# A change to a kernel

A Trainium2 kernel in Tile. Each change is traced through the code before it is run; then its result is given, and at the end why.

## The inputs

From the reference program:

~~~python
D_MODEL = 2048
BATCH = 1
SEQ = 512
DEPTH = 1
CHUNK = 64
GDN_HEAD_DIM = 128
GDN_WIDTH = D_MODEL // 2
GDN_HEADS = GDN_WIDTH // GDN_HEAD_DIM
SC_WIDTH = D_MODEL - GDN_WIDTH
GDN_CONV = 4
SC_CONV = 3
FFN_CONV = 3
N_MEM = 256
XATTN_HEADS = 4
XATTN_HEAD_DIM = D_MODEL // XATTN_HEADS
D_FF = ((8 * D_MODEL // 3 + 255) // 256) * 256
N_MIX_IN = 4 * GDN_WIDTH + 2 * GDN_HEADS + 3 * SC_WIDTH
EPS = 1e-6
kernel_name = 'hybrid_gdn_shortconv_memxattn_convffn'
_drawn_inputs = setup_inputs
def setup_inputs(seed: int = 0) -> dict:
    key = jax.random.key(seed)
    ks = jax.random.split(key, 24)
    L, D = DEPTH, D_MODEL
    out_scale = (3 * DEPTH) ** -0.5
    def normal(k, shape, std):
        return jax.random.normal(k, shape, jnp.float32) * std
    def gain(k, shape):
        return 1.0 + normal(k, shape, 0.02)
    dt = jnp.exp(jax.random.uniform(ks[6], (L, GDN_HEADS), jnp.float32,
                                    math.log(1e-3), math.log(1e-1)))
    return {
        'x': normal(ks[0], (BATCH, SEQ, D), 1.0),
        'mem': normal(ks[1], (BATCH, N_MEM, D), 1.0),
        'mix_norm': gain(ks[2], (L, D)),
        'w_mix_in': normal(ks[3], (L, D, N_MIX_IN), D ** -0.5),
        'gdn_conv': normal(ks[4], (L, GDN_CONV, 3 * GDN_WIDTH), GDN_CONV ** -0.5),
        'gdn_a_log': jnp.log(jax.random.uniform(ks[5], (L, GDN_HEADS), jnp.float32, 1.0, 16.0)),
        'gdn_dt_bias': dt + jnp.log(-jnp.expm1(-dt)),
        'gdn_out_norm': gain(ks[7], (L, GDN_HEAD_DIM)),
        'sc_conv': normal(ks[8], (L, SC_CONV, SC_WIDTH), SC_CONV ** -0.5),
        'w_mix_out': normal(ks[9], (L, D, D), D ** -0.5 * out_scale),
        'xattn_norm': gain(ks[10], (L, D)),
        'mem_norm': gain(ks[11], (L, D)),
        'w_xq': normal(ks[12], (L, D, D), D ** -0.5),
        'w_xk': normal(ks[13], (L, D, D), D ** -0.5),
        'w_xv': normal(ks[14], (L, D, D), D ** -0.5),
        'w_xo': normal(ks[15], (L, D, D), D ** -0.5 * out_scale),
        'ffn_norm': gain(ks[16], (L, D)),
        'w_ffn_up': normal(ks[17], (L, D, 2 * D_FF), D ** -0.5),
        'ffn_conv': normal(ks[18], (L, FFN_CONV, 2 * D_FF), FFN_CONV ** -0.5),
        'w_ffn_down': normal(ks[19], (L, D_FF, D), D_FF ** -0.5 * out_scale),
        'final_norm': gain(ks[20], (D,)),
    }
def setup_inputs(seed=0):
    import zlib
    import numpy as np
    out = dict(_drawn_inputs(seed))
    spreads = {}
    factors = {'mix_norm': 3.627,
     'gdn_out_norm': 24.706,
     'xattn_norm': 8.0,
     'mem_norm': 8.0,
     'ffn_norm': 21.286,
     'final_norm': 8.252}
    for name, (base, spread) in spreads.items():
        noise = np.random.default_rng([zlib.crc32(name.encode()), seed]).standard_normal(out[name].shape)
        drawn = base * np.exp(spread * noise) if base else spread * noise
        out[name] = __import__('jax').numpy.asarray(drawn.astype(out[name].dtype))
    for name, factor in factors.items():
        out[name] = (out[name] * factor).astype(out[name].dtype)
    return out
~~~

## The kernel

This version passes the check below. Parts that the changes do not touch are left out, as marked.

~~~python
from contextlib import ExitStack
import numpy as np
import concourse.bass as bass
import concourse.tile as tile
from concourse import mybir
from concourse._compat import with_exitstack
F32 = mybir.dt.float32
F32R = mybir.dt.float32r
AF = mybir.ActivationFunctionType
ALU = mybir.AluOpType
AX = mybir.AxisListType
P = 128
S = 512
D = 2048
KT = D // P
H = 8
# ... lines 17 to 19 left out
DFF = 5632
NF = DFF // P
# ... lines 22 to 26 left out
B = 32
NB = P // B
G = 2
CB = B // G
# ... lines 31 to 38 left out
M_ID, M_U, M_ADDU, M_STRU, M_BLK = range(5)
NMASK = 5
def masks():
# ... lines 42 to 48 left out
    out[:, M_BLK] = row // B == col // B
    return out
def identities():
    out = np.zeros((P // G, G, CB, B), np.float32)
    for c in range(B):
        out[:, c // CB, c % CB, c] = 1.0
    return out.reshape(P, CB * B)
@with_exitstack
def trunk(ctx: ExitStack, tc: tile.TileContext, g):
    nc = tc.nc
    cpool = ctx.enter_context(tc.tile_pool(name="cpool", bufs=1))
    tp = ctx.enter_context(tc.tile_pool(name="tp", bufs=64))
    wp = ctx.enter_context(tc.tile_pool(name="wp", bufs=3))
    sp = ctx.enter_context(tc.tile_pool(name="sp", bufs=2))
    psm = ctx.enter_context(tc.tile_pool(name="psm", bufs=3, space=bass.MemoryType.PSUM))
    psg = ctx.enter_context(tc.tile_pool(name="psg", bufs=5, space=bass.MemoryType.PSUM))
    dpool = ctx.enter_context(tc.tile_pool(name="dpool", bufs=1, space=bass.MemoryType.DRAM))
# ... lines 66 to 68 left out
    nd_d = [dpool.tile([4, 4, NB, B, B], F32, tag=f"nd_d{i}", name=f"nd_d{i}") for i in range(2)]
    xd_d = [dpool.tile([4, 4, NB, B, B], F32, tag=f"xd_d{i}", name=f"xd_d{i}") for i in range(2)]
# ... lines 71 to 73 left out
    y_d = dpool.tile([H, P, S], F32, tag="y_d", name="y_d")
    x2t_d = dpool.tile([4, P, D], F32, tag="x2t_d", name="x2t_d")
    hf_d = dpool.tile([NF // 2, 7, P, S // 2], F32, tag="hf_d", name="hf_d")
    gc_d = dpool.tile([4, H, P], F32, tag="gc_d", name="gc_d")
    uid = [0]
    def nm(s):
        uid[0] += 1
        return f"{s}_{uid[0]}"
    def T(s, dt=F32):
        return tp.tile([P, S], dt, tag="t", name=nm(s))
    def PM(s="pm"):
        return psm.tile([P, S], F32, tag="pm", name=nm(s))
    def PG(s="pg"):
        return psg.tile([P, S], F32, tag="pg", name=nm(s))
    def v4(ap):
        return ap.rearrange("p (j c) -> p j c", j=4)
# ... lines 90 to 102 left out
    def mrep(i):
        return mk[:, i : i + 1, :].broadcast_to([P, 4, P])
# ... lines 105 to 108 left out
    def wpiece(src):
        st = wp.tile([P, 1024], F32, tag="wst", name=nm("wst"), bufs=WST)
# ... lines 111 to 115 left out
        hi = wp.tile([P, 1024], F32R, tag="whi", name=nm("whi"))
        lo = wp.tile([P, 1024], F32R, tag="wlo", name=nm("wlo"))
        nc.scalar.copy(hi, st)
        nc.vector.tensor_tensor(lo, st, f(hi), op=ALU.subtract)
        return hi, lo
    def split(t, s):
        th, tl = T(s + "h", F32R), T(s + "l", F32R)
        nc.scalar.copy(th, t)
        nc.vector.tensor_tensor(tl, t, f(th), op=ALU.subtract)
        return th, tl
    def mm3(ps, wh, wl, xh, xl, first, last):
        nc.tensor.matmul(ps, wh, xh, start=first, stop=False)
        nc.tensor.matmul(ps, wh, xl, start=False, stop=False)
        nc.tensor.matmul(ps, wl, xh, start=False, stop=last)
    def mm2(ps, wh, wl, x, first, last):
        n = x.shape[1] // 2
        nc.tensor.matmul(ps, wh, x, start=first, stop=False, skip_group_check=True)
        nc.tensor.matmul(ps[:, n:], wl, x[:, :n], start=False, stop=last, skip_group_check=True)
    def mm2s(ps, hi, lo, xs, first, last):
        n = xs[0].shape[1] // 2
        for k, x in enumerate(xs):
            nc.tensor.matmul(ps, hi[:, k * P : (k + 1) * P], x, start=first and k == 0, stop=False, skip_group_check=True)
# ... lines 138 to 152 left out
    def weave(chain, wait):
        chains.append([chain, clock[0] + wait, True])
# ... lines 155 to 167 left out
    def piece():
        while order and len(ahead) < 2:
            ahead.append(wpiece(order.pop(0)))
        return ahead.pop(0)
# ... lines 172 to 177 left out
    def rsqrt_begin(ms, ps, scale, bias):
        n = ms.shape[1]
        y, t = (T(s2)[:, :n] if n >= 256 else sp.tile([P, n], F32, tag=f"rs{n}{s2}", name=nm(s2)) for s2 in ("rsy", "rst"))
        nc.scalar.activation(y, ps, AF.Ln, scale=scale, bias=bias)
        nc.scalar.activation(y, y, AF.Exp, scale=-0.5)
# ... lines 183 to 203 left out
    def add_squares(acc, x, first):
        if first:
# ... lines 206 to 215 left out
    def mem_parts(i):
        for k in range(2):
            mw = T("mw", F32R)
            sl = slice(k * NMEM, (k + 1) * NMEM)
            c = col(C_MEMN + 2 * i + k)
            nc.scalar.activation(mw[:, :NMEM], m2s[i][:, sl], AF.Identity, scale=c)
            nc.vector.scalar_tensor_tensor(mw[:, NMEM:], m2s[i][:, sl], c, f(mw)[:, :NMEM], op0=ALU.mult, op1=ALU.subtract)
            mws.append(mw)
    early, eraw = {}, {}
    def early_load(i, q, c0=0, c1=1024):
        if c0 == 0:
            eraw[q, i] = wp.tile([P, 1024], F32, tag="wst", name=nm("wst"), bufs=WST)
# ... lines 228 to 232 left out
    for _ in range(WARM):
        nc.tensor.matmul(v4(warm), onesr, onesr.unsqueeze(1).broadcast_to([P, 4, P]), start=True, stop=True)
    with tc.manual_schedule(engines={mybir.EngineType.Activation, mybir.EngineType.DVE, mybir.EngineType.SP}):
# ... lines 236 to 253 left out
        nc.scalar.activation(na, col(C_ALOG, 8), AF.Exp)
# ... lines 255 to 258 left out
    def mem_cols():
        psr = PG("psrm")
        for mt in range(2):
            for k in range(2):
                c = slice(k * NMEM + mt * P, k * NMEM + (mt + 1) * P)
# ... lines 264 to 275 left out
    def mem_halves(t):
        th = T("kth", F32R)
        nc.scalar.copy(th[:, :NMEM], t)
        nc.vector.tensor_tensor(th[:, NMEM:], t, f(th)[:, :NMEM], op=ALU.subtract)
# ... lines 280 to 282 left out
    def values(w, then, beside):
        srcs = [w[r, i] for r in range(2, KT) for i in range(2)]
        out, sums, halves_ = [], [], []
        ps = [PG("psk") for _ in range(2)]
        for i in range(2):
            for k in range(8):
                for q in range(2):
                    hi, lo = early[q, 2 * i + k // 4]
                    c = slice(k % 4 * P, (k % 4 + 1) * P)
                    mm2(ps[q], hi[:, c], lo[:, c], mws[8 * i + k], i == 0 and k == 0, i == 1 and k == 7)
        sums += ps
        def finish():
            due = halves_.pop(0) if halves_ else None
            if sums:
                halves_.append(mem_sum(sums.pop(0), False))
            if due is not None:
                out.append(mem_halves(due))
        for j in range(len(srcs)):
# ... lines 301 to 311 left out
            mm2s(ps, *ready.pop(0), mws[8 * i : 8 * i + 8], i == 0, i == 1)
            if i == 1:
                sums.append(ps)
        while sums or halves_:
# ... lines 316 to 329 left out
        nc.vector.tensor_tensor(xacc, xacc, sq, op=ALU.add)
    def mem_squares(i):
        sq = T("sq")
        nc.scalar.activation(sq, m2s[i], AF.Square)
        nc.gpsimd.dma_start(macc, sq, accum_op=ALU.add)
    HK = KT // 2
    S2 = S // 2
    LO, HI = slice(0, S2), slice(S2, S)
    def norm_x(n):
        i = n // 2 + n % 2 * HK
        nc.vector.scalar_tensor_tensor(xts[i], xts[i], col(C_MIXN + i), r0[0], op0=ALU.mult, op1=ALU.mult)
    folds = [(hd, ng, q) for hd in range(XH) for ng in range(4) for q in range(2)]
    fold_w = []
    def fold_pieces(n):
        while len(fold_w) < min(n, len(folds)):
            fold_w.append(wpiece(g["w_xo"][folds[len(fold_w)]]))
    NG = 2 * H
    wba = T("wba").rearrange("p (k n) -> p k n", k=KT)
    nc.vector.memset(wba, 0.0)
    def beside_values(j):
        if j < 6:
            load_x(2 if j else 6)
        elif j == 6:
            nc.sync.dma_start(wba[:, :, 0:NG], g["w_ba"])
        elif j == 20:
            nc.sync.dma_start(mk, g["masks"])
        if 0 < j <= 8:
            squares(2 * j - 2)
# ... lines 358 to 370 stand in the diff
    ident = mk[:, M_ID, :]
    psba = PM("psba")
    def gate_rows(m):
        for n, k in enumerate((2 * m, 2 * m + HK, 2 * m + 1, 2 * m + 1 + HK)):
            nc.tensor.matmul(psba[n * B : (n + 1) * B], wba[:, k], xts[k], start=m == 0, stop=m == 3, skip_group_check=True)
    tt = nc.vector.tensor_tensor
    tbs, uss = [], []
    def open_pool(kept, name, bufs, **more):
        stack = ctx.enter_context(ExitStack())
        kept[:] = [stack, stack.enter_context(tc.tile_pool(name=nm(name), bufs=bufs, **more))]
    def TB(s, dt=F32):
        return tbs[1].tile([P, S], dt, tag="tb", name=nm(s))
    def US(t):
        return uss[1].tile([P, 1024], F32, tag="us", name=nm(t))
    xop = {}
    def operands():
        for r in (1, 2, 3, 4, 5, 6, 7):
            xop[r] = []
    def beside(t):
        o = T("xo", F32R)
        nc.scalar.copy(o[:, LO], t)
        tt(o[:, HI], t, f(o)[:, LO], op=ALU.subtract)
        return o
    def up_prepare(xa, xb):
        xop[1].append(beside(xa[:, LO]))
        xop[2].append(beside(xb[:, LO]))
        xop[3].append(beside(xb[:, HI]))
        tc_, td = TB("tc"), TB("td")
        tt(tc_[:, LO], xa[:, HI], xa[:, LO], op=ALU.subtract)
        tt(tc_[:, HI], xb[:, HI], tc_[:, LO], op=ALU.subtract)
        tt(td[:, LO], xa[:, HI], xb[:, HI], op=ALU.subtract)
        tt(td[:, HI], xb[:, LO], tc_[:, HI], op=ALU.subtract)
        for t, left, right in ((tc_, 5, 6), (td, 7, 4)):
            xop[left].append(beside(t[:, LO]))
            xop[right].append(beside(t[:, HI]))
    def raw(src):
        t = wp.tile([P, 1024], F32, tag="wst", name=nm("wst"), bufs=WST)
        nc.sync.dma_start(t, src)
        return t
    def wsplit(t):
        hi = wp.tile([P, 1024], F32R, tag="whi", name=nm("whi"))
        lo = wp.tile([P, 1024], F32R, tag="wlo", name=nm("wlo"))
        nc.scalar.copy(hi, t)
        tt(lo, t, f(hi), op=ALU.subtract)
        return hi, lo
    def pair_loads(blocks, pos):
        w11, w12, w21, w22 = blocks
        buf = US if pos else lambda t: wp.tile([P, 1024], F32, tag="wst", name=nm(t), bufs=WST)
        s1 = buf("s1")
        if pos == 1:
            nc.gpsimd.dma_start(s1, w21)
        else:
            nc.sync.dma_start(s1, w21)
            nc.gpsimd.dma_start(s1, w22, accum_op=ALU.add)
        a11, a22, a12 = raw(w11), raw(w22), raw(w12)
        if pos == 1:
            return a11, a12, a22, s1, s1
        s3 = buf("s3")
        nc.scalar.activation(s3, a11, AF.Identity, scale=-1.0)
        nc.gpsimd.dma_start(s3, w21, accum_op=ALU.add)
        return a11, a12, a22, s1, s3
    def begin_parts(first):
        a11, a12, a22, s1, s3 = first
        first += [wsplit(a11), wsplit(a12)]
        tt(a11, s1, a11, op=ALU.subtract)
        tt(a12, a12, a11, op=ALU.subtract)
    def begin_products(first):
        px, py = PG("px"), PM("py")
        def some(ps, w, r, low, k0, k1):
            dst, src = (ps[:, HI], LO) if low else (ps, slice(0, S))
            for k in range(k0, k1):
                nc.tensor.matmul(dst, w[low][:, k * P : (k + 1) * P], xop[r][k][:, src], start=low == 0 and k == 0, stop=low == 1 and k == HK - 1, skip_group_check=True)
        bx, by = (px, first[5], 1), (py, first[6], 2)
        for args, low, k0 in ((bx, 0, 0), (bx, 1, 0), (by, 0, 0), (bx, 0, HK - 1), (bx, 1, HK - 1), (by, 1, 0), (by, 0, HK - 1), (by, 1, HK - 1)):
            some(*args, low, k0, HK if k0 else HK - 1)
        first += [px, py]
    def product(ps, w, r, first):
        mm2s(ps, *w, xop[r], first, True)
    def together(t):
        tt(t[:, LO], t[:, LO], t[:, HI], op=ALU.add)
    def quad_left(pos, blocks, first, *between):
        if pos:
            a11, a12, a22, s1, s3 = pair_loads(blocks, pos)
            w1 = wsplit(a11)
            px = PG("px")
            product(px, w1, 1, True)
        else:
            a11, a12, a22, s1, s3, w1, w2, px, py = first
        ga = T("ga")
        nc.scalar.copy(ga, px)
        if pos:
            w2 = wsplit(a12)
            py = PM("py")
            product(py, w2, 2, True)
        between[0]()
        tt(ga, py, ga, op=ALU.add)
        together(ga)
# ... lines 468 to 475 stand in the diff
        else:
            s2 = a11
        product(px, wsplit(s2), 6, False)
        gb = T("gb")
        nc.scalar.copy(gb, px)
        between[2]()
        pz = PG("pz")
        product(pz, wsplit(s1), 5, True)
        ub = T("ub")
# ... lines 485 to 494 stand in the diff
            tt(a12, a12, s2, op=ALU.subtract)
        product(pz, wsplit(a12), 3, False)
        tt(gb, pz, gb, op=ALU.add)
        if whole:
            tt(ga[:, HI], gb[:, LO], gb[:, HI], op=ALU.add)
        else:
            together(gb)
        product(px, wsplit(a22), 4, False)
        ua = T("ua")
        nc.scalar.copy(ua[:, HI], px[:, HI])
        tt(ua[:, LO], px[:, LO], ua[:, HI], op=ALU.add)
        if whole:
            tt(ua[:, HI], ub[:, LO], ub[:, HI], op=ALU.add)
        return ga, gb, ua, ub
    def nothing():
        pass
    quads = []
    for i in range(0, 8, 2):
        quads += [(40 + i, 48 + i, "ch", i), (41 + i, 49 + i, "ch", i + 1), (32 + i, 33 + i, "b", i)]
    for h in range(H):
        quads += [(4 * h, 4 * h + 1, "qk", h), (4 * h + 2, 4 * h + 3, "vz", h)]
    def mix_blocks(pos):
        ta, tb_ = quads[pos][:2]
        return [g["w_mix"][t, q] for t in (ta, tb_) for q in range(2)]
    operands()
    open_pool(tbs, "tb", 8)
    ready_at = (0, 1, 3, 5, 7, 8, 10, 12)
    with tc.manual_schedule(engines={mybir.EngineType.PE}):
        for step in range(4 * XH):
            hd, ng = divmod(step, 4)
            fold_pieces(2 * step + 2)
            if step in (5, 7):
                norm_x(step + 7)
                norm_x(step + 8)
# ... lines 529 to 535 left out
            elif step == 14:
                norm_end(begun, rmem[:, 0])
            if step == 4 * XH - 2:
                fold_pieces(2 * step + 4)
                first = list(pair_loads(mix_blocks(0), 0))
            pss = [PG("psmo") for _ in range(2)]
            for q in range(2):
                hi, lo = fold_w[2 * step + q]
                for mt in range(2):
                    for k in range(2):
# ... lines 546 to 548 left out
                        msl = slice(mt * P, (mt + 1) * P)
                        wsl = slice(k * S, (k + 1) * S)
# ... lines 551 to 553 left out
            if step == 4 * XH - 1:
                begin_parts(first)
            for mt in range(2):
                mt_t = TB("mo")
                nc.scalar.activation(mt_t, pss[mt], AF.Identity, scale=rmc[:, mt : mt + 1])
                nc.scalar.dma_start(mo_d[2 * hd + mt][:, ng * S : (ng + 1) * S], mt_t)
        begin_products(first)
# ... lines 561 to 566 left out
    def gates(ps):
        rows = T("rows")
        nc.scalar.copy(rows, ps)
        yield 0, 1.5
        pst = PG("psbt")
        for j in range(4):
            nc.tensor.transpose(v4(pst)[:, j], v4(rows)[:, j], ident)
        bat = cpool.tile([P, 4, 2 * H], F32, tag="bat", name="bat")
        nc.vector.tensor_reduce(bat, v4(pst).rearrange("p j (q n) -> p j n q", n=B)[:, :, : 2 * H], axis=AX.X, op=ALU.add)
        nc.scalar.activation(beta, bat[:, :, 0:8], AF.Exp, scale=-1.0)
# ... lines 577 to 580 left out
        nc.scalar.activation(tmp1, tmp1, AF.Exp, scale=-1.0)
        nc.scalar.activation(tmp1, tmp1, AF.Ln, bias=1.0)
        nc.vector.scalar_tensor_tensor(gr, gr, 0.0, tmp1, op0=ALU.max, op1=ALU.add)
        nc.vector.scalar_tensor_tensor(gr, gr, -1.0, rep4(na), op0=ALU.mult, op1=ALU.mult)
        yield 0.9, 8.0
# ... lines 586 to 591 left out
        nc.vector.tensor_tensor(kd, gl, gc, op=ALU.subtract)
        nc.scalar.activation(kd, kd, AF.Exp)
        nc.scalar.activation(egl, gl, AF.Exp)
        yield 0.9, 1.5
# ... lines 596 to 600 left out
    def conv(ps, acc, c, taps):
        nc.scalar.activation(acc, ps, AF.Identity, scale=col(c + taps - 1))
        for i in range(1, taps):
            nc.vector.scalar_tensor_tensor(acc[:, i:], ps[:, : S - i], col(c + taps - 1 - i), acc[:, i:], op0=ALU.mult, op1=ALU.add)
    def silu2(src, c):
        acc = T("cv")
        conv(src, acc, c, 4)
        nc.scalar.activation(src, acc, AF.Tanh, scale=0.5)
# ... lines 609 to 613 left out
    def left_tail(kind, i, a, b):
        if kind == "qk":
            keep(0, i, silu2(a, C_GCONV + i * 4))
        elif kind == "vz":
            keep(2, i, silu2(a, C_GCONV + (16 + i) * 4))
        elif kind == "b":
            tt(a, a, sc_y[i], op=ALU.mult)
            nc.scalar.dma_start(ysc_d[i], a)
    def right_tail(kind, i, a, b):
        if kind == "qk":
            keep(1, i, silu2(b, C_GCONV + (8 + i) * 4))
        elif kind == "vz":
            th = T("th")
            nc.scalar.activation(th, b, AF.Tanh, scale=0.5)
            nc.vector.scalar_tensor_tensor(b, th, 1.0, b, op0=ALU.add, op1=ALU.mult)
            keep(3, i, b)
        elif kind == "b":
            tt(b, b, sc_y[i + 1], op=ALU.mult)
            nc.scalar.dma_start(ysc_d[i + 1], b)
        else:
            tt(a, a, b, op=ALU.mult)
            y = sc_y[i] = cpool.tile([P, S], F32, tag="xacc" if i % 2 else "macc", name=nm("ysc"))
            c = C_SCONV + 3 * i
            nc.scalar.activation(y, a, AF.Identity, scale=col(c + 2))
# ... lines 638 to 641 left out
    def run_tails():
        while tails:
            right_tail(*tails.pop())
# ... lines 645 to 653 left out
    def some_parts():
        for i in range(KT // 4):
            mem_parts(i)
    for pos, (_, _, kind, i) in enumerate(quads):
        if pos == 1:
            tbs[0].close()
            open_pool(uss, "us", 4, reuse_waits="tile")
        last = pos == len(quads) - 1
        left = quad_left(pos, mix_blocks(pos) if pos else None, first, nothing, tails_and_mem if last else run_tails, nothing, some_parts if last else nothing)
        ga, _, ua, _ = quad_right(pos, left, True)
        if last:
            for n in range(KT // 4, KT // 2):
                mem_parts(n)
        left_tail(kind, i, ga, ua)
        tails.append((kind, i, ga, ua))
        if pos > 1:
            next(gate_steps, None)
    run_tails()
    uss[0].close()
    dstack = ctx.enter_context(ExitStack())
    dq = dstack.enter_context(tc.tile_pool(name="dq", bufs=8))
    def DQ(s):
        return dq.tile([P, S], F32, tag="dq", name=nm(s))
    def four(ps, lhs, rhs):
        for n in range(4):
            nc.tensor.matmul(v4(ps)[:, n], v4(lhs)[:, n], v4(rhs)[:, n], start=True, stop=True)
    def turn4(ps, t):
# ... lines 681 to 687 stand in the diff
        return d
    def load_decay(hb, j):
        gb = T("gb")
        nc.sync.dma_start(v4(gb), gc_d[j, 4 * hb : 4 * hb + 4, :].unsqueeze(0).broadcast_to([P, 4, P]))
        return gb
    def prepare_chunk(hb, j):
        i = hb, j
        H4 = slice(4 * hb, 4 * hb + 4)
        gb, k, q = load_decay(hb, j), load4("k", 1, hb, j), load4("q", 0, hb, j)
        yield 0, 9.0
        dt = at[i] = DQ("dt")
        for n in range(4):
            nc.vector.scalar_tensor_tensor(v4(dt)[:, n], v4(gb)[:, n], gc[:, j, 4 * hb + n : 4 * hb + n + 1], mk[:, M_ADDU, :], op0=ALU.subtract, op1=ALU.add)
        nc.scalar.activation(dt, dt, AF.Exp)
        pst, psk = PG("pskt"), PG("pskk")
# ... lines 703 to 709 stand in the diff
        nc.vector.tensor_scalar(ss, ss, 4.0 * EPS, None, op0=ALU.add)
        bk[i] = sp.tile([P, 4], F32, tag="bk", name=nm("bk"), bufs=8)
        nc.vector.reciprocal(bk[i], ss)
        nc.vector.tensor_tensor(bk[i], bk[i], beta[:, j, H4], op=ALU.mult)
# ... lines 714 to 722 stand in the diff
        yield 0, 1.5
        psq = PG("pskq")
# ... lines 725 to 740 stand in the diff
            src = nd_d[hb][:, :, :, i * B // 2 : (i + 1) * B // 2, :].rearrange("j n b r c -> (j n b) (r c)")
            nc.sync.dma_start(t, src.unsqueeze(1).broadcast_to([P // G, G, B * B // 2]))
            ab.append(t.rearrange("p (r c) -> p r c", c=B))
        xb = T("xb")
        nc.sync.dma_start(xb, g["idb"])
        x = xb.rearrange("p (c r) -> p c r", c=CB)
        tm = T("tm")
        yield 0, 10.0, 0
        for m in range(B - 1):
            r, n = B - 1 - m, min(m + 1, CB)
            t = tm[:, : r * n].rearrange("p (c i) -> p c i", c=n)
            am = ab[m // (B // 2)][:, m % (B // 2), m + 1 :].unsqueeze(1).broadcast_to([P, n, r])
            nc.vector.tensor_tensor(t, am, x[:, :n, m : m + 1].broadcast_to([P, n, r]), op=ALU.mult)
# ... lines 754 to 760 stand in the diff
        yield 0, 0, 0
    def solve(hb, j):
        i = hb, j
        v = vv[i] = load4("v", 2, hb, j)
        xd = T("xd")[:, : 4 * B].rearrange("p (j r) -> p j r", j=4)
        nc.sync.dma_start(xd, xd_d[hb][j].rearrange("n b c r -> (b c) n r"))
        yield 0, 5.0, 0
        pt[i] = T("pt")
        p_ = v4(pt[i])
        blk = mk[:, M_BLK, :].rearrange("p (b c) -> p b c", c=B).unsqueeze(1).broadcast_to([P, 4, NB, B])
        nc.vector.tensor_tensor(p_.rearrange("p j (b c) -> p j b c", c=B), xd.unsqueeze(2).broadcast_to([P, 4, NB, B]), blk, op=ALU.mult)
        yield 0, 8.0
        psa = PG("psa")
        turn4(psa, pt[i])
        bt = T("bt")
        nc.scalar.copy(bt, psa)
        psv = PG("psvt")
        turn4(psv, v)
        nc.vector.tensor_tensor(v4(v), v4(psv), bc(nk[i], P), op=ALU.mult)
        yield 1.0, 8.0
        gb, k, q = load_decay(hb, j), load4("k", 1, hb, j), load4("q", 0, hb, j)
        for s in (32, 64):
            pairs = [(slice(2 * a * s, (2 * a + 1) * s), slice((2 * a + 1) * s, (2 * a + 2) * s)) for a in range(P // (2 * s))]
            ps1 = PG("ps1")
            ww = T("ww")
            for ev, od in pairs:
                for n in range(4):
                    nc.tensor.matmul(v4(ps1)[od, n, ev], v4(nt[i])[ev, n, od], v4(bt)[ev, n, ev], start=True, stop=True)
            for ev, od in pairs:
                nc.scalar.copy(v4(ww)[od, :, ev], v4(ps1)[od, :, ev])
            yield 0.5, 4.0
            ps2 = PG("ps2")
            for ev, od in pairs:
                for n in range(4):
                    nc.tensor.matmul(v4(ps2)[ev, n, od], v4(ww)[od, n, ev], p_[od, n, od], start=True, stop=True)
            if s == 32:
                ev, od = pairs[0]
                for n in range(4):
                    nc.tensor.matmul(v4(ps2)[od, n, ev], p_[od, n, od], v4(ww)[od, n, ev], start=True, stop=True)
                nc.vector.tensor_tensor(v4(bt)[od, :, ev], v4(bt)[od, :, ev], v4(ps2)[od, :, ev], op=ALU.subtract)
            for ev, od in pairs:
                nc.vector.tensor_tensor(p_[ev, :, od], p_[ev, :, od], v4(ps2)[ev, :, od], op=ALU.subtract)
            yield (0.7, 4.0) if s == 32 else (0.7, 1.0, 0)
        nc.scalar.activation(gb, gb, AF.Exp)
# ... lines 805 to 807 left out
        solved[i] = True
        yield 0, 0, 0
    def recur(hb):
        st = None
        H4 = slice(4 * hb, 4 * hb + 4)
        for j in range(4):
            i = hb, j
            while i not in solved:
                yield 0, 1.0
            r = vv[i]
            if j:
                pr = PG("pr")
                four(pr, ke[i], st)
                nc.vector.tensor_tensor(r, r, pr, op=ALU.subtract)
                yield 0.9, 4.0
            pv = PG("pv")
            four(pv, pt[i], r)
            vn = T("vn")
            nc.vector.tensor_tensor(v4(vn), v4(pv), bc(bk[i], P), op=ALU.mult)
            if 0 < j < 3:
                sn = T("st")
                nc.vector.tensor_tensor(v4(sn), v4(st), bc(egl[:, j, H4], P), op=ALU.mult)
            yield 0.9, 2.5
            pso = PG("pso")
            for n in range(4):
                if j:
                    nc.tensor.matmul(v4(pso)[:, n], v4(st)[:, n], v4(qd[i])[:, n], start=True, stop=False)
                nc.tensor.matmul(v4(pso)[:, n], v4(vn)[:, n], v4(at[i])[:, n], start=j == 0, stop=True)
            if j < 3:
                pss = PG("pss")
                four(pss, kx[i], vn)
                if j:
                    nc.vector.tensor_tensor(sn, sn, pss, op=ALU.add)
                else:
                    sn = T("st")
                    nc.vector.tensor_copy(sn, pss)
                st = sn
            weave(scaled(hb, j, pso), 2.0)
            yield 2.5, 3.0
    def scaled(hb, j, pso):
        q = qq[hb, j]
        s1, o = T("s1"), T("so")
        nc.scalar.activation(s1, pso, AF.Square)
# ... lines 851 to 857 stand in the diff
        psn = PG("psn")
# ... lines 859 to 877 stand in the diff
        return t
    def out_row(n, xs):
        ps = PM("psx1")
        hi, lo = piece()
        for k in range(8):
            mm3(ps, hi[:, k * P : (k + 1) * P], lo[:, k * P : (k + 1) * P], *xs[k], k == 0, k == 7)
            place(0.69)
        return ps
    kts = []
    for n in range(KT):
        ps = PM("psk")
        for i in range(2):
            hi, lo = piece()
            for k in range(8):
                nc.tensor.matmul(ps, hi[:, k * P : (k + 1) * P], mws[8 * i + k], start=i == 0 and k == 0, stop=False, skip_group_check=True)
                place(0.23)
            for k in range(8):
                nc.tensor.matmul(ps[:, NMEM:], lo[:, k * P : (k + 1) * P], mws[8 * i + k][:, :NMEM], start=False, stop=i == 1 and k == 7, skip_group_check=True)
                place(0.12)
        kts.append(mem_out(ps))
    yp, yl = [], []
    for i in range(KT):
        if 8 <= i < 12:
            yl += [loaded(ysc_d[2 * (i - 8) + n]) for n in range(2)]
        if 9 <= i < 13:
            yp += [split(yl[2 * (i - 9) + n], "yp") for n in range(2)]
        for q in range(2):
            hi, lo = piece()
            ps = PM("pswk")
            for hh in range(2):
                dst = ps[:, hh * NMEM : (hh + 1) * NMEM]
                for k in range(4):
                    c = slice(hh * S + k * P, hh * S + (k + 1) * P)
# ... lines 911 to 918 left out
            nc.scalar.activation(wk, ps, AF.Identity, scale=col(C_XN + i))
# ... lines 920 to 930 left out
    yp = [split(loaded(y_d[h]), "yp") for h in range(H)]
# ... lines 932 to 953 left out
    def turn():
        while probs:
            j, gq, pr = probs.pop(0)
            pt4 = PG("ppt")
            for a in range(4):
                nc.tensor.transpose(v4(pt4)[:, a], v4(pr)[:, a], ident)
            for a in range(4):
                dst = slice(j * P, (j + 1) * P)
                nc.scalar.copy(pth[4 * gq + a][:, dst], v4(pt4)[:, a])
                nc.vector.tensor_tensor(ptl[4 * gq + a][:, dst], v4(pt4)[:, a], f(pth[4 * gq + a])[:, dst], op=ALU.subtract)
    for half in range(2):
        for gq in range(2):
            pss = [(PG if gq else PM)("pss") for _ in range(2)]
            for kp in range(KT // 2):
# ... lines 968 to 970 left out
                for tq in range(2):
                    tsl = slice((2 * half + tq) * P, (2 * half + tq + 1) * P)
                    for k in range(2):
                        kk = 2 * kp + k
                        xh, xl = x1p[kk]
                        wsl = slice(k * S, (k + 1) * S)
# ... lines 977 to 981 left out
            for tq in range(2):
                j = 2 * half + tq
                s3 = pss[tq].rearrange("p (h m) -> p h m", h=2)
                mx = sp.tile([P, 2], F32, tag="mx", name=nm("mx"))
                nc.vector.tensor_reduce(mx, s3, axis=AX.X, op=ALU.max)
# ... lines 987 to 989 left out
                sm = sp.tile([P, 2], F32, tag="sm", name=nm("sm"))
                for hh in range(2):
                    nc.scalar.activation(p3[:, hh], s3[:, hh], AF.Exp, bias=mx[:, hh : hh + 1], scale=rs1[:, j : j + 1], accum_out=sm[:, hh : hh + 1])
# ... lines 993 to 1011 left out
    KD = NF // 2
    up_order = [pos // 2 + pos % 2 * KD for pos in range(NF)]
    def up_blocks(pos):
        i = up_order[pos]
        return [g["w_up"][q] for q in ((i, 0), (i, 1), (NF + i, 0), (NF + i, 1))]
    turned = []
    def turn_rest():
        if turned:
            n, x1 = turned.pop()
            psT = PG("psxt")
            for j in range(4):
                nc.tensor.transpose(v4(psT)[:, j], v4(x1)[:, j], ident)
            x2t = cpool.tile([P, S], F32, tag="macc", name=nm("x2t"))
            nc.scalar.copy(x2t, psT)
            nc.scalar.dma_start(x2t_d[:, :, n * P : (n + 1) * P].rearrange("j p c -> p j c"), v4(x2t))
# ... lines 1027 to 1035 left out
    with tc.manual_schedule(engines={mybir.EngineType.PE}):
# ... lines 1037 to 1039 left out
        for idx in range(KT):
# ... lines 1041 to 1044 left out
            if idx == KT - 2:
                first = list(pair_loads(up_blocks(0), 0))
            if idx > 1:
                out_proj(0)
            turn_rest()
            out_proj(1, idx)
            if idx == KT - 1:
                begin_parts(first)
# ... lines 1053 to 1057 left out
            nc.scalar.activation(xs, x1, AF.Identity, scale=col(C_FFNN + n))
# ... lines 1059 to 1061 left out
        begin_products(first)
    A11, NS2, A12 = 2, 3, 5
    phases = ((0, 2), (2, 4), (4, 6), (6, 7))
    slots = [(ph, k, j) for ph in range(3) for k in range(KD) for j in range(2)] + [(3, k, 0) for k in range(KD)]
    store, sums, pieces, fac, fraw, held = {}, {}, {}, {}, {}, {}
# ... lines 1067 to 1082 left out
    def sum_parts(ts):
        hi = wp.tile([P, 1024], F32R, tag="whi", name=nm("whi"))
        lo = wp.tile([P, 1024], F32R, tag="wlo", name=nm("wlo"))
# ... lines 1086 to 1088 left out
        for i, t in enumerate(ts):
            sl = slice(i * n, (i + 1) * n)
            tt(lo[:, sl], t, f(hi)[:, sl], op=ALU.subtract)
        return hi, lo
    def prepare(i):
        if i >= len(slots) or i in sums:
# ... lines 1095 to 1099 left out
        elif ph == 0:
            t = block(0, 1, k)
            store[k] = halves(US("store")) if k >= KD - 4 else [T("store") for _ in range(2)]
            for dst, x, y in zip(store[k], halves(t), halves(held[0])):
                tt(dst, x, y, op=ALU.subtract)
            ts = store[k]
        elif ph == 1 and j == 0:
            held[0] = block(0, 0, k)
            ts = [held[0]]
        elif ph == 1:
            for dst, y in zip(store[k], halves(held[0])):
                tt(dst, dst, y, op=ALU.subtract)
            ts = store[k]
        elif ph == 2 and j == 0:
            ts = [block(1, 0, k)]
        elif ph == 3 and k % 2 == 0:
# ... lines 1116 to 1123 left out
        sums[i] = ts
    def make(i):
        prepare(i)
        prepare(i + 1)
        if i < len(slots) and i not in pieces:
            pieces[i] = sum_parts(sums.pop(i))
    def add_block():
        if adding:
            k = adding.pop(0)
# ... lines 1133 to 1135 left out
    def unit_conv(u, t):
        cv = T("ucv")
        cc = C_FCONV + 3 * t
        nc.scalar.activation(cv, u, AF.Identity, scale=col(cc + 2))
# ... lines 1140 to 1152 left out
    def up_half(pos, uu, gate):
        i, k = up_order[pos], pos // 2
        cv = unit_conv(uu, NF + i)
        if pos % 2 == 0:
            h1[:] = [cpool.tile([P, S], F32, tag="macc", name=nm("h1"))]
# ... lines 1158 to 1160 left out
        tt(gate, gate, cv, op=ALU.mult)
# ... lines 1162 to 1164 left out
    def unit_sums(pos, gate, n):
        k = pos // 2
        a, b = h1[0], gate
        if n == 0:
            s21 = cpool.tile([P, 2, NMEM], F32, tag="rmem", name=nm("s21"))
            s43 = cpool.tile([P, S], F32, tag="xacc", name=nm("s43"))
            sums4[:] = [s21, s43]
            tt(s21[:, 1], a[:, HI], b[:, HI], op=ALU.add)
            tt(s21[:, 0], a[:, LO], s21[:, 1], op=ALU.subtract)
            return
        s21, s43 = sums4
        tt(s43[:, HI], a[:, HI], a[:, LO], op=ALU.subtract)
        tt(s43[:, LO], b[:, LO], s21[:, 0], op=ALU.add)
        nc.scalar.dma_start(hf_d[k, 3:5].rearrange("f p s -> p f s"), s21)
        nc.scalar.dma_start(hf_d[k, 0:2].rearrange("f p s -> p f s"), s43.rearrange("p (f s) -> p f s", f=2))
        nc.scalar.dma_start(hf_d[k, 5:7].rearrange("f p s -> p f s"), b.rearrange("p (f s) -> p f s", f=2))
    held_up = []
    def run_held():
        if held_up:
            pos, ua, ub, gate = held_up.pop()
            if isinstance(gate, tuple):
                gate = gate_half(up_order[pos], normed(*gate, "ug"))
            up_half(pos, normed(ua, ub, "uu"), gate)
    def first_units():
        for k in range(5):
            fac_load(0, k)
    def norm_rest():
        r2[0] = norm_end(r2[0])
    def norm_rows():
        if not r2:
            r2.append(norm_begin([acc2]))
    for i in range(NF):
# ... lines 1197 to 1203 stand in the diff
            held_up.append((i, ua, ub, gate))
            continue
        a12, a22, s2, s3, px, pz, ga, gb, ub = left
        with tc.manual_schedule(engines={mybir.EngineType.Activation, mybir.EngineType.DVE}):
            product(px, wsplit(s3), 7, False)
            tt(a12, a12, s2, op=ALU.subtract)
            product(pz, wsplit(a12), 3, False)
            w4 = wsplit(a22)
            fac_split(0, 0)
            tt(ub, px, ub, op=ALU.add)
            product(px, w4, 4, False)
            make(0)
            tt(gb, pz, gb, op=ALU.add)
            make(1)
            ua = T("ua")
            nc.scalar.copy(ua, px)
            fac_split(0, 1)
    tail = []
    def gate_sum():
        together(gb)
        tail.append(normed(ga, gb, "ug"))
    def up_sum():
        together(ua)
        together(ub)
        tail.append(normed(ua, ub, "uu"))
    def conv_step(c, a=0):
        if not a:
            cv = T("ucv")
            tail.append(cv)
            nc.scalar.activation(cv, tail[-2], AF.Identity, scale=col(c + 2))
# ... lines 1234 to 1238 left out
    last_i = up_order[NF - 1]
    sums2 = []
    later = [gate_sum, lambda: conv_step(C_FCONV + 3 * last_i), lambda: conv_step(C_FCONV + 3 * last_i, 2), gated, up_sum,
             lambda: conv_step(C_FCONV + 3 * (NF + last_i)), lambda: conv_step(C_FCONV + 3 * (NF + last_i), 2),
             lambda: tt(tail[1], tail[1], tail[3], op=ALU.mult)]
    later += [lambda n=n: unit_sums(NF - 1, tail[1], n) for n in range(2)]
# ... lines 1245 to 1250 left out
    def rows(bs, w, xs, off, first, last, only=None):
        hi, lo = w
        xh, xl = xs
        for b in range(4) if only is None else (only,):
            t, ns = b // 2, b % 2
            c = slice(off + t * P, off + (t + 1) * P)
            n = slice(ns * S, (ns + 1) * S)
            mm3_(bs[b], xh[:, c], xl[:, c], hi[:, n], lo[:, n], first, last)
    def mm3_(ps, xh, xl, wh, wl, first, last):
        nc.tensor.matmul(ps, xh, wh, start=first, stop=False)
# ... lines 1261 to 1264 left out
    def square(dst, ss, m):
        nc.scalar.activation(PG("sq"), dst, AF.Square, accum_out=ss[:, m : m + 1])
    def total(ss, n):
        tot, ms, y = (sp.tile([P, n], F32, tag=f"fa{n}{s2}", name=nm(s2)) for s2 in ("tot", "ms2", "fy"))
        nc.vector.tensor_reduce(tot, ss.rearrange("p (j m) -> p j m", j=n), axis=AX.X, op=ALU.add)
        nc.scalar.activation(y, tot, AF.Sqrt, scale=1.0 / D, bias=cst[:, 0:1])
        nc.vector.tensor_scalar(ms, tot, 1.0 / D, EPS, op0=ALU.mult, op1=ALU.add)
        return ms, y
    def refined(ms, y):
        t = sp.tile([P, ms.shape[1]], F32, tag=f"fa{ms.shape[1]}ft", name=nm("ft"))
# ... lines 1275 to 1279 left out
    def factor(ss, n):
        return refined(*total(ss, n))
# ... lines 1282 to 1285 left out
    with tc.manual_schedule(engines={mybir.EngineType.Activation, mybir.EngineType.DVE, mybir.EngineType.Pool, mybir.EngineType.PE}):
        for i, (ph, k, j) in enumerate(slots):
# ... lines 1288 to 1300 left out
            if later and k > 0:
                later.pop(0)()
# ... lines 1303 to 1306 left out
            rows(bs[j], pieces.pop(i), fac[fkey(ph, k)], (k % 2 if ph == 3 else 1 - j if ph == 2 else j) * S2, k == 0, k == KD - 1)
# ... lines 1308 to 1313 left out
            elif ph == 0:
# ... lines 1315 to 1319 left out
            elif ph == 1 and j == 0:
# ... lines 1321 to 1323 left out
            elif ph == 1:
# ... lines 1325 to 1332 left out
            elif ph == 2 and j == 0:
                for q in range(4):
                    tt(c11[q], c11[q], bs[0][q], op=ALU.add)
            elif ph == 2:
                ss01 = sp.tile([P, 8], F32, tag="ss01", name="ss01")
                ss23 = sp.tile([P, 8], F32, tag="ss23", name="ss23")
# ... lines 1339 to 1362 left out
        def last_scaled(q, r, queue):
            o = T("o")
            nc.scalar.activation(o, u2[q], AF.Identity, scale=r)
# ... lines 1366 to 1385 left out
def kernel(**inputs):
# ... lines 1387 to 1399 left out
    w_mix = tiles(np.concatenate(order, axis=1))
# ... lines 1401 to 1404 left out
    cols = np.concatenate(
        [vec(a["mix_norm"][0]), vec(a["xattn_norm"][0]), vec(a["mem_norm"][0]), vec(a["ffn_norm"][0]), vec(a["final_norm"]),
         taps(a["gdn_conv"][0]), taps(a["sc_conv"][0]), taps(a["ffn_conv"][0]), vec(a["gdn_out_norm"][0]),
         np.broadcast_to(a["gdn_a_log"][0], (P, H)), np.broadcast_to(a["gdn_dt_bias"][0], (P, H))], axis=1)
    arrays = {
# ... lines 1410 to 1422 left out
        "w_dn": np.ascontiguousarray(a["w_ffn_down"][0].reshape(NF, P, 2, 1024).transpose(0, 2, 1, 3)),
# ... lines 1424 to 1433 left out
~~~

## The check

Each version is built for the chip and then run in the instruction-level simulator with its race detector on. The run must end, and the outputs must be finite and agree with the reference within bounds. A version can fail by a data race, a semaphore race, a deadlock, NaN or inf, wrong values, a read of memory that it has not written, or a refusal by the build. The simulator fills memory that was never written with NaN and refuses most reads of bytes that still belong to an earlier tile. Tile gives a tile its slot at its first write; tiles of one tag take their slots in the order in which the code first writes them, while other ready work may be reordered; a deadlock over slots is found when the kernel is built.

## Change 1, to the kernel above

~~~diff
--- before.py
+++ after.py
@@ -358,13 +358,13 @@
             squares(2 * j - 1)
         elif 8 < j < 16:
             mem_squares(j - 8)
-        if j == 10:
+        if j == 12:
             r0.append(norm_begin([xacc]))
-        elif j == 12:
+        elif j == 14:
             r0[0] = norm_end(r0[0])
-        elif j > 12 and j < 25:
-            norm_x(j - 13)
-        elif j == 25:
+        elif 14 < j < 27:
+            norm_x(j - 15)
+        elif j == 27:
             mem_cols()
     with tc.manual_schedule(engines={mybir.EngineType.PE, mybir.EngineType.SP, mybir.EngineType.Activation, mybir.EngineType.DVE}):
         vts = values(g["w_xv"], fold_pieces, beside_values)
@@ -468,8 +468,9 @@
         between[1]()
         if pos == 1:
             s1 = US("s1")
-            tt(s1, s3, a22, op=ALU.add)
-            tt(s3, s3, a11, op=ALU.subtract)
+            with tc.issue_after(behind[0].ins):
+                tt(s1, s3, a22, op=ALU.add)
+                tt(s3, s3, a11, op=ALU.subtract)
         if pos:
             s2 = US("s2")
             tt(s2, s1, a11, op=ALU.subtract)
@@ -485,10 +486,11 @@
         nc.scalar.copy(ub, pz)
         between[3]()
         return a12, a22, s2, s3, px, pz, ga, gb, ub
+    behind = []
     def quad_right(pos, left, whole):
         a12, a22, s2, s3, px, pz, ga, gb, ub = left
         product(px, wsplit(s3), 7, False)
-        tt(ub, px, ub, op=ALU.add)
+        behind[:] = [tt(ub, px, ub, op=ALU.add)]
         if not whole:
             together(ub)
         if pos:
@@ -681,7 +683,7 @@
         for n in range(4):
             nc.tensor.transpose(v4(ps)[:, n], v4(t)[:, n], ident)
     kx, nt, at, bk, nk, pt, vv, ke, qd, qq = ({} for _ in range(10))
-    prepared, solved = [0, 0], {}
+    prepared, solved, sums = [0, 0], {}, {}
     def load4(s2, t, hb, j):
         d = T(s2)
         nc.sync.dma_start(v4(d), qkvz_d[t, 4 * hb : 4 * hb + 4, :, j * P : (j + 1) * P].rearrange("h p c -> p h c"))
@@ -703,7 +705,9 @@
         turn4(pst, k)
         four(psk, k, k)
         yield 1.4, 2.5, 0
-        ss = sp.tile([P, 4], F32, tag="ss", name=nm("ss"), bufs=3)
+        if j == 0:
+            sums[hb] = sp.tile([P, 16], F32, tag="ss", name=nm("ss"))
+        ss = sums[hb][:, 4 * j : 4 * j + 4]
         junk = T("junk")
         for n in range(4):
             nc.scalar.activation(v4(junk)[:, n], v4(pst)[:, n], AF.Square, accum_out=ss[:, n : n + 1])
@@ -714,9 +718,6 @@
         kx[i] = T("kx")
         nc.vector.tensor_tensor(v4(kx[i]), v4(pst), bc(kd[:, j, H4], P), op=ALU.mult)
         yield 0, 1.5, 0
-        nk[i] = sp.tile([P, 4], F32, tag="nk", name=nm("nk"), bufs=8)
-        nc.scalar.activation(nk[i], ss, AF.Ln, scale=0.25)
-        nc.scalar.activation(nk[i], nk[i], AF.Exp, scale=0.5)
         nt[i] = T("nt")
         for n in range(4):
             nc.vector.scalar_tensor_tensor(v4(nt[i])[:, n], v4(psk)[:, n], bk[i][:, n : n + 1], v4(dt)[:, n], op0=ALU.mult, op1=ALU.mult)
@@ -725,16 +726,19 @@
         four(psq, k, q)
         yield 0.9, 1.5, 0
         nc.vector.tensor_tensor(dt, psq, dt, op=ALU.mult)
-        nd = T("nd")
-        nc.vector.tensor_tensor(v4(nd), v4(nt[i]), mrep(M_BLK), op=ALU.mult)
-        ndc = T("ndc")[:, : 4 * B].rearrange("p (j c) -> p j c", j=4)
-        nc.vector.tensor_reduce(ndc, v4(nd).rearrange("p j (b c) -> p j c b", c=B), axis=AX.X, op=ALU.add)
-        nc.sync.dma_start(nd_d[hb][j].rearrange("n b r c -> (b r) n c"), ndc)
+        for b in range(NB):
+            d = slice(b * B, (b + 1) * B)
+            nc.gpsimd.dma_start(nd_d[hb][j][:, b].rearrange("n r c -> r n c"), v4(nt[i])[d, :, d])
         prepared[hb] += 1
         yield 0, 0, 0
     def invert(hb):
         while prepared[hb] < 4:
             yield 0, 1.0, 0
+        n16 = sp.tile([P, 16], F32, tag="nk", name=nm("nk"))
+        nc.scalar.activation(n16, sums[hb], AF.Ln, scale=0.25)
+        nc.scalar.activation(n16, n16, AF.Exp, scale=0.5)
+        for j in range(4):
+            nk[hb, j] = n16[:, 4 * j : 4 * j + 4]
         ab = []
         for i in range(2):
             t = T("ab")
@@ -754,7 +758,7 @@
             nc.vector.tensor_tensor(x[:, :n, m + 1 :], x[:, :n, m + 1 :], t, op=ALU.subtract)
             if m % 2:
                 yield 0, 2.75, 0
-        nc.sync.dma_start(xd_d[hb].rearrange("j n b (g c) r -> (j n b g) c r", g=G), x)
+        nc.gpsimd.dma_start(xd_d[hb].rearrange("j n b (g c) r -> (j n b g) c r", g=G), x)
         for j in range(4):
             weave(solve(hb, j), 4.0 + 8.0 * j)
         weave(recur(hb), 30.0)
@@ -851,7 +855,6 @@
         nc.scalar.activation(o, pso, AF.Identity, scale=hgain)
         nc.scalar.activation(q, q, AF.Square, scale=0.128)
         nc.gpsimd.tensor_tensor(s1, s1, q, op=ALU.add)
-        z = load4("z", 3, hb, j)
         yield 0, 4.0, 0
         sh, sl = split(s1, "sn")
         yield 0, 6.0
@@ -859,19 +862,27 @@
         nc.tensor.matmul(psn, onesr, sh, start=True, stop=False)
         nc.tensor.matmul(psn, onesr, sl, start=False, stop=True)
         nc.scalar.activation(s1, psn, AF.Ln, bias=cst[:, 1:2], scale=1.0 / P)
-        nc.scalar.activation(s1, s1, AF.Exp, scale=-0.5)
-        yield 0.5, 2.5, 0
-        nc.vector.tensor_tensor(o, o, s1, op=ALU.mult)
-        nc.gpsimd.tensor_tensor(o, o, z, op=ALU.mult)
-        nc.sync.dma_start(y_d[4 * hb : 4 * hb + 4, :, j * P : (j + 1) * P].rearrange("h p c -> p h c"), v4(o))
+        kept.setdefault(hb, []).append((s1, o))
+        yield 0.5, 1.0, 0
+        if j < 3:
+            return
+        for n in range(4):
+            s1, o = kept[hb][n]
+            z = load4("z", 3, hb, n)
+            nc.scalar.activation(s1, s1, AF.Exp, scale=-0.5)
+            nc.vector.tensor_tensor(o, o, s1, op=ALU.mult)
+            yield 0, 1.2, 0
+            nc.gpsimd.tensor_tensor(o, o, z, op=ALU.mult)
+            nc.gpsimd.dma_start(y_d[4 * hb : 4 * hb + 4, :, n * P : (n + 1) * P].rearrange("h p c -> p h c"), v4(o))
         yield 0, 0
+    kept = {}
     order += [g["w_xk"][n, i] for n in range(KT) for i in range(2)]
     order += [g["w_xq"][i, q] for i in range(KT) for q in range(2)]
     order += [g["w_mo"][n, 1] for n in range(KT)]
     for hb in range(2):
         for j in range(4):
-            weave(prepare_chunk(hb, j), 4.0 + 10.0 * j + hb * 60.0)
-        weave(invert(hb), 20.0 + hb * 65.0)
+            weave(prepare_chunk(hb, j), 4.0 + 10.0 * j + hb * 75.0)
+        weave(invert(hb), 20.0 + hb * 80.0)
     def loaded(src):
         t = T("yg")
         nc.sync.dma_start(t, src)
@@ -1197,7 +1208,7 @@
         if i == 1:
             tbs[0].close()
             open_pool(uss, "us", 4, reuse_waits="tile")
-        left = quad_left(i, up_blocks(i) if i else None, first, norm_rest if i == 1 else turn_rest, run_held, first_units if i == NF - 1 else nothing, norm_rows)
+        left = quad_left(i, up_blocks(i) if i else None, first, norm_rest if i == 1 else turn_rest, nothing if i == 1 else run_held, first_units if i == NF - 1 else nothing, run_held if i == 1 else norm_rows)
         if i < NF - 1:
             ga, gb, ua, ub = quad_right(i, left, False)
             gate = gate_half(up_order[i], normed(ga, gb, "ug")) if i else (ga, gb)
~~~

### Trace

1. The hunks in order.
- a. `beside_values`: `norm_begin` moves to j=12, `norm_end` to 14, `norm_x` to 15..26, `mem_cols` to 27.
- b. `quad_left`, pos 1: the two `tt` on `s1`, `s3` go inside `tc.issue_after(behind[0].ins)`.
- c. `quad_right`: `behind` keeps the add into `ub`.
- d. New dict `sums`.
- e. `ss` becomes a 4-column slice of one `[P,16]` tile per `hb`; tag "ss", `bufs` 3 to the pool's 2.
- f. The `nk` Ln/Exp leave `prepare_chunk`.
- g. `nd`, `ndc` go; four gpsimd DMAs write `nd_d` from `nt[i]`.
- h. `invert` makes `n16`, tag "nk", `bufs` 8 to 2.
- i. The `xd_d` store moves to gpsimd.
- j. `scaled`: Exp, multiplies, `z` load and `y_d` store are deferred to the j=3 chain; tag "t" tiles live longer.
- k. Weave waits for hb=1 grow.
- l. FFN loop, i=1: `run_held` moves from `between[1]` to `between[3]`.

2. Hunk a. `srcs` has (16−2)·2 = 28 entries, so j runs 0..27. Does j=27 occur? It is the last trip; the call to `beside` sits in lines left out. `14 < j < 27` gives n = 0..11, the same twelve as 13..24 gave. `r0[0]` is finished at j=14, before `norm_x(0)` at j=15. `squares` ends at j=8, before j=12. `mem_squares` ends at j=15, before `mem_cols` at 27. Steps 5 and 7 supply n = 12..15, so all sixteen tiles are normed once.

3. Hunks b, c. `behind = []` is bound in `trunk` before any call. In the mixer loop `quad_right(0, ...)` fills it before `quad_left(1)`; the FFN loop does likewise at i=0, since 0 < NF−1. All three instructions are on VectorE, and the edge points from later code to earlier code. It agrees with program order and closes no cycle.

4. Hunks d, e. Does `sums` collide? `values` has its own local `sums`. The later `store, sums, ... = {}` rebinds it in the down projection, after the out-projection has consumed `y_d`. Tag "ss" has two tiles, hb 0 and 1, for two slots. `weave` waits are 4, 14, 24, 34, so chain j=0 reaches the allocation before j=1 slices it. Columns 0:4, 4:8, 8:12, 12:16 are written by `accum_out` at n=0..3, then shifted in place by `4.0 * EPS`.

5. Hunks f, h. `n16` reads all sixteen columns only after `prepared[hb] == 4`, so each has its writer. `nk[hb, j]` is set before `weave(solve(...))`, and `solve` reads `bc(nk[i], P)`. Two tiles, two slots. The arithmetic, exp(0.5·ln(0.25·ss)), is unchanged. The ScalarE neighbours are ordinary tracked activations; the removed block carried only data waits.

6. Hunk g, addresses. `nd_d[hb][j]` is `[n, b, r, c]`; `[:, b]` rearranged gives `[r=32, n=4, c=32]`. The source `v4(nt[i])[d, :, d]` is partitions 32b..32b+31, four heads, columns 32b..32b+31: `[32,4,32]`. For b=0 that is rows 0..31, columns 0..31; for b=3, 96..127 both ways. Partitions come from dim 0, both sides are fp32, and the four destinations are disjoint.

7. Hunk g, values. The old path was `nt * M_BLK` summed over b, and `M_BLK` is `row // B == col // B`, so it selected exactly the diagonal block. The DMA copies the same numbers. Could the unmasked diagonal or lower part matter? The old mask kept it too, and `am` reads only columns `m + 1 :` of row m. `dt` is overwritten after `nt` is formed, and the DMA reads `nt`, which the printed lines do not rewrite. All four b and four j are issued before `prepared` reaches 4, so the `ab` loads find `nd_d[hb]` fully written.

8. Ordering across queues. The Trainium skill, "DMA: Bandwidth & Descriptors", states that a DMA reading what another wrote needs the first one's completion semaphore, whatever the queue. `nd_d`, `xd_d` and `y_d` are `dpool` tiles, so the sync-queue readers get that wait from the tile dependency. Descriptor counts: 128 runs of 128 bytes per `nd_d` DMA; `xd_d` is 128 partitions of 16·32 contiguous floats; `y_d` is 512 runs of 512 bytes. All are plain copies without transpose, and none touches PSUM, so gpsimd may issue them.

9. Hunk j, order. `recur` weaves `scaled(hb, j)` once per trip, each with identical yields up to the append, so `kept[hb]` fills as j = 0,1,2,3. When j=3 passes its append, the list holds four entries. `kept = {}` is bound before the chains run; the `kept` of `open_pool` is a parameter. Trip n=0 takes Exp(−0.5·ln), multiplies `o`, multiplies by `z` of chunk 0 and stores columns 0:128. Trip n=3 stores 384:512 with `z` of chunk 3. `psn` is read by the Ln before the yield, and `pso` as before, so PSUM lifetimes are unchanged. The return at j<3 follows a three-element yield; how the chain driver treats that is in lines left out. The same holds for the drain before `loaded(y_d[h])`.

10. Hunk j, slots of tag "t" (64). Extra held: up to six tiles per `hb` (`s1`, `o` for j=0..2). Freed: `nd`, `ndc` per chunk, and `z` is loaded later. Long-lived in this phase: `mws` 16, `kts` up to 16, and per `hb` `kx`, `nt`, `pt`, `vv`, `qq`, up to 20, with `ke`, `qd` made in lines left out. While `s1`, `o` accumulate, each recur trip releases `pt`, `vv`, `kx` of its chunk, and `nt` went in `solve`, so the hb count falls as the held count rises. Hunk k starts hb=1 15 units later, which lowers the overlap. The total cannot be formed from the printed lines; a slot deadlock stays possible, not shown.

11. Hunk l. At i=0 `between[3]` is `norm_rows`, so `r2` is begun. At i=1 `norm_rest` ends it at `between[0]`; `norm_rows` at i=1 was a no-op through `if not r2`, so dropping it loses nothing. At i=1 `run_held` at `between[3]` pops (0, ua, ub, (ga, gb)) before the loop, after `quad_right(1)`, appends entry 1, and i=2 pops that at `between[1]`. `h1` from pos 0 is written before pos 1 reads it. Four "t" tiles live a little longer beside 56 `xop` tiles (7 × 8) and `ga`, `gb`, `ub` of quad 1: 56+4+3 = 63. `run_held` then takes `normed` as the 64th. Whether it frees `ga`, `gb` first rests on `normed`, which is left out. If it reads `ga` and `gb` into one new tile, the count goes 64, then 62, and `ucv` and `gate` fit. A live `r2[0]` in tag "t" would make 64 before `normed` and block. `xop` may be shorter-lived than assumed only if its parts differ, and `beside` takes `T("xo")`. The margin is at most one slot, and the printed lines do not settle it.

12. Weighing. No fault certain on every schedule was found. The possible one is a slot deadlock on tag "t", first in the recurrence (step 10), and more tightly at FFN i=1 (step 11); both rest on lines left out. The riskiest new access is the gpsimd write of `nd_d` read by the `ab` load, closed by `while prepared[hb] < 4` and the tracked DRAM tile. On the printed lines the version should pass, with a build-time deadlock as the main alternative.

Verdict before the run: it passes the check (chance of passing: 62 in 100).

### Result

The version deadlocked.

~~~text
DeadlockException: Deadlock detected!
Tile ug_2585_14119 (needed by I-14120, InstTensorTensor from kernel.py::1157) is waiting for a slot of tag 't' of pool 'tp' (bufs=64); all of that tag's slots are held by ga_2543_13876, ga_2572_14041, gb_2548_13908, gb_2580_14094, rsy_2555_13937, ua_2563_14005, ub_2552_13931, ub_2584_14117, xo_2338_12953, xo_2339_12956, xo_2340_12959, xo_2343_12968, xo_2344_12971, xo_2345_12974, xo_2346_12977, xo_2365_13074, xo_2366_13077, xo_2367_13080, xo_2370_13089, xo_2371_13092, xo_2372_13095, xo_2373_13098, xo_2392_13195, xo_2393_13198, xo_2394_13201, xo_2397_13210, xo_2398_13213, xo_2399_13216, xo_2400_ [cut]
Tile whi_2627_14380 (needed by I-14382, InstTensorCopy from kernel.py::413) is waiting for a slot of tag 'whi' of pool 'wp' (bufs=3); all of that tag's slots are held by whi_2616_14290, whi_2623_14335, whi_2625_14358.
Tile wst_2666_14607 (needed by I-14608, InstDMACopy from kernel.py::408) is waiting for a slot of tag 'wst' of pool 'wp' (bufs=5); all of that tag's slots are held by wst_2601_14218, wst_2633_14414, wst_2634_14416, wst_2635_14418, wst_2665_14605.
Tile s3_2668_14611 (needed by I-14612, InstActivation from kernel.py::429) is waiting for a slot of tag 'us' of pool 'us_2564' (bufs=4); all of that tag's slots are held by s1_2632_14411, s1_2664_14602, s2_2647_14479, s3_2636_14420.
If the tiles on a line above must be live at the same time, raise bufs= for their tag or give some of them another tag.
  line 1440, in kernel: with tile.TileContext(nc) as tc:
~~~

## Trying a fix

Step 11 names this. The printed holders, `ga_2543` to `ub_2584` plus `rsy_2555`, make eight; 56 `xo` tiles (list cut) likely fill the other slots, so `ug_2585` finds none of 64. The repair runs `run_held` at `between[1]`, before `gb_2580` and `ub_2584` take slots.

~~~diff
--- before.py
+++ after.py
@@ -1209,5 +1209,5 @@
             tbs[0].close()
             open_pool(uss, "us", 4, reuse_waits="tile")
-        left = quad_left(i, up_blocks(i) if i else None, first, norm_rest if i == 1 else turn_rest, nothing if i == 1 else run_held, first_units if i == NF - 1 else nothing, run_held if i == 1 else norm_rows)
+        left = quad_left(i, up_blocks(i) if i else None, first, norm_rest if i == 1 else turn_rest, run_held, first_units if i == NF - 1 else nothing, norm_rows)
         if i < NF - 1:
             ga, gb, ua, ub = quad_right(i, left, False)
~~~

At `between[1]` of i=1 only `ga` of the new quad is live: 56 + 4 + 1 + 1 = 62 slots, so `ug` is the 63rd and its two sources can then go. This is the order of the passing version. All other hunks stay. The remaining risk is a race or wrong values in the gpsimd stores or the deferred `scaled` tail, which this build stop hid; the printed lines show none. Chance of passing: 84 in 100.

The patched version passed the check.

The run confirms that the patched version builds and passes, with the deferred `scaled` tail, the gpsimd stores and the other hunks in place; it tested no hunk alone and was not run on a chip. The patch cures the fault. It gives up hunk l, so `run_held` again comes before the `s1` and `s3` work at i=1. By the count, `between[2]`, before `ub = T("ub")`, was another place, with 63 live.

## Why change 1 failed

The rule is Tile's slot rule as the check states it: a tile gets its slot at its first write, and one tag's tiles are first written in code order. The limit is the code's `bufs=64` on `tp`.

Quad 0's tiles are freed only through `ug` and `uu`, which `run_held` makes. Quad 1's wait on work that comes after `ug`, the `xo` tiles serve every quad, and the norm factor is likely read by `normed`. So nothing ahead of `ug` in that order can free a slot. The `whi`, `wst` and `us` lines are likely back-pressure.

Before the change, `run_held` at `between[1]` came ahead of the first writes of quad 1's `gb` and `ub`. That order protected these lines.

On a chip. The build stops while the instructions are being ordered, so no program exists and nothing reaches a chip.

The trace in hindsight. Step 11 found the place and counted one tile short in its main line: "56+4+3 = 63". It named the live `r2[0]` that would block, then left it open.

The printed code pointed to the answer. `rsqrt_begin` takes its tiles from `T(s2)` when `n >= 256`, and `norm_x` multiplies a full-width `xts[i]` by `r0[0]`, so a norm factor of this kind is likely a "t" tile. `norm_rows` makes `r2` at i=0, and `norm_rest` at i=1 puts the finished factor back in it. With it, "64, then 62" does not hold.

Step 12 treated the case as resting on "lines left out", forecast a pass, and named `nd_d` as the riskiest access.

The recurrence deadlock of step 10 did not occur: the patched version keeps the deferred `s1` and `o` of `scaled` as the change wrote them, and it builds.

To carry over. When a callback that frees tiles of a nearly full tag is moved later, list every tile of that tag live at the new point, including long-lived ones made in helpers such as a norm factor, plus the first tile the callback allocates. If one unresolved tile separates the count from `bufs`, trace it to its allocator before forecasting.
